# A change to a kernel

A Trainium2 kernel in raw Bass. Each change is traced through the code before it is run; then its result is given, and at the end why.

## The inputs

From the reference program:

~~~python
D_MODEL = 1024
BATCH = 1
SEQ = 512
DEPTH = 1
N_MEM = 256
GDN_HEADS = 8
GDN_DK = 128
GDN_DV = 128
GDN_KW = GDN_HEADS * GDN_DK
GDN_VW = GDN_HEADS * GDN_DV
SHORT_CONV = 4
CHUNK = 64
CONV_CH = D_MODEL
CONV_WIDTH = 31
XATTN_HEADS = 4
XATTN_HD = D_MODEL // XATTN_HEADS
D_FF = 2816
QKV_W = 2 * GDN_KW + GDN_VW
IN_SIZES = (QKV_W, GDN_VW, GDN_HEADS, GDN_HEADS, 2 * CONV_CH, 2 * D_MODEL)
IN_WIDTH = QKV_W + GDN_VW + 2 * GDN_HEADS + 2 * CONV_CH + 2 * D_MODEL
DN_ALPHA = (2 * DEPTH) ** 0.25
DN_BETA = (8 * DEPTH) ** -0.25
LN_EPS = 1e-5
RMS_EPS = 1e-6
_first_inputs = first_inputs
_narrow_inputs = first_inputs
HEAD_DIM = 64
RET_HEADS = 8
NSA_HEADS = 8
NSA_KV_HEADS = 2
NSA_GROUP = NSA_HEADS // NSA_KV_HEADS
D_RET = RET_HEADS * HEAD_DIM
D_NSA = NSA_HEADS * HEAD_DIM
D_MIX = D_RET + D_NSA
D_KV = NSA_KV_HEADS * HEAD_DIM
N_BRANCH = 3
RET_CHUNK = 128
ROPE_THETA = 10000.0
CMP_BLOCK = 32
CMP_STRIDE = 16
CMP_HIDDEN = 256
SLC_BLOCK = 64
SLC_TOPK = 16
EPS = 1e-6
def setup_inputs(seed=0):
    out = dict(first_inputs(seed))
    for name, value in second_inputs(seed + 1).items():
        if name != "x":
            out[name + "_2"] = value
    for name, value in third_inputs(seed + 2).items():
        if name != "x":
            out[name + "_3"] = value
    return out
def setup_inputs(seed=0):
    import zlib
    import numpy as np
    out = dict(_drawn_inputs(seed))
    spreads = {}
    factors = {'b_gate_3': 8.0}
    for name, (base, spread) in spreads.items():
        noise = np.random.default_rng([zlib.crc32(name.encode()), seed]).standard_normal(out[name].shape)
        drawn = base * np.exp(spread * noise) if base else spread * noise
        out[name] = __import__('jax').numpy.asarray(drawn.astype(out[name].dtype))
    for name, factor in factors.items():
        out[name] = (out[name] * factor).astype(out[name].dtype)
    return out
~~~

## The kernel

This version passes the check below. Parts that the changes do not touch are left out, as marked.

~~~python
import numpy as np
import concourse.bass as bass
from concourse import mybir
F32 = mybir.dt.float32
F32R = mybir.dt.float32r
ACT = mybir.ActivationFunctionType
ALU = mybir.AluOpType
AX = mybir.AxisListType
P = 128
T = 512
D = 1024
KC = D // P
NT = T // P
DFF = 2816
FC = DFF // P
N_MEM = 256
ALPHA = 2.0 ** 0.25
LN_EPS = 1e-5
RMS_EPS = 1e-6
# ... lines 20 to 22 left out
CHUNK = 64
# ... lines 24 to 27 left out
HD = 64
# ... lines 29 to 36 left out
MLA_QK = 96
# ... lines 38 to 70 left out
        self.sem, self.base, self.pending, self.times = sem, 0, 0, 1
    def at(self, n):
        return n + self.base
    def n(self, by=1, times=1):
        self.pending += by * times
        return by
# ... lines 77 to 80 left out
        at = (nc.sbuf_base + 63) // 64 * 64
# ... lines 82 to 90 left out
        self.pair = place("pair_scratch", [P, 2 * KC, T], F32, at)
        at += 2 * KC * T * 4
        self.A = place("arena", [P, 56, T], F32, at)
# ... lines 94 to 103 left out
        self.small = place("small", [P, 1184], F32, at)
        at += 1184 * 4
        assert at <= nc.sbuf_usable_end
        self.ps = nc.alloc_psum_tensor("psum", [P, 8, 512], F32)
    def s(self, name):
        if name not in self.signals:
            self.signals[name] = Signal(self.nc.alloc_semaphore(name))
        return self.signals[name]
    def eps(self, value):
        return self.vec("eps", {LN_EPS: 0, RMS_EPS: 1, 1.0: 2, 64 * RMS_EPS: 3}[value])
    def mat(self, name):
        return self.mats[:, MAT[name], :]
    def block_mask(self, name):
        at = BLOCKS.index(name)
# ... lines 118 to 129 left out
    pairs = (n - peeled - 2) // 2
    done = peeled
# ... lines 132 to 140 left out
def stream_load(K, sp, name, between=None):
# ... lines 142 to 159 left out
def stream_split_lo(K, pool, name, after=None, ahead=False):
# ... lines 161 to 174 left out
def stream_act(K, act, name, evac=None, unroll=False, first=None, ahead=False):
# ... lines 176 to 185 left out
def stream_dve(K, dve, name, evac, unroll=False):
    tile_loop(dve, name, lambda t, g, uses, slot, times: evac(t, g, slot, times), unroll)
def three_products(K, out, whi, wlo, xhi, xlo, start, stop):
    K.nc.tensor.matmul(out, whi, xhi, start=start, stop=False)
    K.nc.tensor.matmul(out, whi, xlo, start=False, stop=False)
    return K.nc.tensor.matmul(out, wlo, xhi, start=False, stop=stop)
def stream_pe(K, pe, name, n=T, t0=0, split=False, x=None, ready="x_split", mid=None, peeled=0):
    xhi, xlo = x or (K.xhi, K.xlo)
    free = [K.s("bank_free_0"), K.s("bank_free_1")]
    done = [K.s("first_done"), K.s("tile_done")]
# ... lines 196 to 254 left out
        self.K = K
# ... lines 256 to 258 left out
        K, s = self.K, self.K.s
# ... lines 260 to 267 left out
                act.wait_ge(s("x_back").sem, s("x_back").at(0))
# ... lines 269 to 271 left out
        K, s = self.K, self.K.s
# ... lines 273 to 278 left out
        split_chunks(self.K, dve, 0, own=2)
    def pe(self, pe):
        K, s = self.K, self.K.s
# ... lines 282 to 296 left out
    done, split = K.s("y_hi_done"), K.s("y_split")
# ... lines 298 to 302 left out
def split_chunks(K, dve, unit, n=KC, width=T, x=None, own=KC):
    s, other = K.s("x_hi_done"), K.s("x_hi_act")
    xhi, xlo = x or (K.xhi, K.xlo)
    units = unit if isinstance(unit, list) else [unit + c for c in range(n)]
# ... lines 307 to 319 left out
def cast_chunks(K, act, unit, own, width=T, x=None):
    s = K.s("x_hi_act")
    xhi, xlo = x or (K.xhi, K.xlo)
    units = unit if isinstance(unit, list) else [unit + c for c in range(KC)]
    for c in range(own, KC):
        K.nc.scalar.activation(xhi[:, c, :width], K.A[:, units[c], :width], ACT.Copy).then_inc(s.sem, s.n())
def phase_ffn_in(K, name, weight=0.5, norm=None):
# ... lines 327 to 336 left out
                sp.dma_start(K.small[:, 0:320], K.dram["small"]).then_inc(K.s("loaded").sem, 16)
# ... lines 338 to 382 left out
    whole = n - 4
# ... lines 384 to 440 left out
    def __init__(self, K, last, wait_chunk, squares, scratch, shift_bank, t0=0, alpha=ALPHA):
        self.K, self.last, self.wait_chunk, self.squares, self.t0, self.alpha = K, last, wait_chunk, squares, t0, alpha
# ... lines 443 to 459 left out
        K, s, v = self.K, self.K.s, self.K.nc.vector
# ... lines 461 to 480 left out
        K, s, v = self.K, self.K.s, self.K.nc.vector
# ... lines 482 to 492 left out
        K, s = self.K, self.K.s
# ... lines 494 to 498 left out
        K, s, mm = self.K, self.K.s, self.K.nc.tensor.matmul
# ... lines 500 to 524 left out
        K, s = self.K, self.K.s
# ... lines 526 to 546 left out
    slot, rows = g % 2, slice(8 * half, 8 * half + 8)
# ... lines 548 to 550 left out
    ins = K.nc.scalar.activation(K.whi[:, slot, rows, :], K.raw[:, slot, rows, :], ACT.Copy)
# ... lines 552 to 562 left out
    slot, rows = g % 2, slice(8 * half, 8 * half + 8)
    pool.wait_ge(K.s("hi_ready").sem, g + 1)
    ins = K.nc.gpsimd.tensor_tensor(K.wlo[:, slot, rows, :], K.raw[:, slot, rows, :], K.whi[:, slot, rows, :].bitcast(F32),
                                    ALU.subtract)
# ... lines 567 to 569 left out
    def __init__(self, K, g, b, split=True, hi="x_hi_done", done="x_split"):
        self.hi, self.done = hi, done
        self.K, self.g, self.b, self.split = K, g, b, split
    def act(self, act, chunks=range(KC)):
        K, s = self.K, self.K.s
# ... lines 575 to 581 left out
        K, s, v, early = self.K, self.K.s, self.K.nc.vector, ShiftNorm.EARLY
# ... lines 583 to 595 left out
        K, s = self.K, self.K.s
# ... lines 597 to 601 left out
class ConvNorm:
    MEAN, VAR, SHIFT, FACTOR = 4, 5, 6, 7
# ... lines 604 to 606 left out
        self.K = K
# ... lines 608 to 617 left out
        K, s, mm = self.K, self.K.s, self.K.nc.tensor.matmul
# ... lines 619 to 640 left out
        K, s = self.K, self.K.s
# ... lines 642 to 651 left out
        K, s = self.K, self.K.s
# ... lines 653 to 665 left out
        K, s = self.K, self.K.s
# ... lines 667 to 695 left out
        K, s = self.K, self.K.s
# ... lines 697 to 710 left out
        K, s, v = self.K, self.K.s, self.K.nc.vector
# ... lines 712 to 731 left out
def split_lows(K, pool, first_unit, also=None):
# ... lines 733 to 739 left out
    def __init__(self, K, src, g, b, func=ACT.Identity, split=True):
        self.K, self.src, self.g, self.b, self.func, self.split = K, src, g, b, func, split
    def act(self, act):
        K, s = self.K, self.K.s
# ... lines 744 to 754 left out
        K, s = self.K, self.K.s
# ... lines 756 to 761 left out
def phase_stream(K, label, names, pe=None, act=None, dve=None, load=None, load_next=None, pe_last=None, presplit=None, presplit_to=None, width=T,
                 norm=None, beside=None, shift=None, ahead=False, between=None):
# ... lines 764 to 886 left out
    done, kept, squared = s("long_done"), s("long_kept"), s("squared")
# ... lines 888 to 904 left out
        for n, (c, back) in enumerate(tap_order()):
# ... lines 906 to 961 left out
        for _ in range(7 if t < 12 else 16):
# ... lines 963 to 979 left out
    gates = GdnGates(K)
# ... lines 981 to 985 left out
        self.K, self.by_token, self.a_in, self.b_in = K, K.ps[:, 6, 0:64], K.ps[:, 4, 0:32], K.ps[:, 4, 32:64]
    def f(self, at, n=32):
# ... lines 988 to 993 left out
        step = self.K.s("gates_dve")
# ... lines 995 to 997 left out
        K = self.K
        K.nc.vector.tensor_copy(self.f(AB, 64), self.by_token).then_inc(K.s("ab_copied").sem, K.s("ab_copied").n())
    def pe_start(self, pe):
        K, s = self.K, self.K.s
        pe.wait_ge(s("ab_copied").sem, s("ab_copied").at(0))
        values = self.f(AB, 64).rearrange("p (i x s) -> p s x i", x=GDN_HEADS, s=2)
        for side in range(2):
# ... lines 1005 to 1007 left out
                last = K.nc.tensor.matmul(out[:, r], K.mat("ident")[:, CHUNK * r:CHUNK * r + CHUNK], values[:, side],
                                          start=True, stop=True)
        last.then_inc(s("gates_turned").sem, s("gates_turned").n())
    def dve_first(self, dve):
        K, f, by_head, link, v = self.K, self.f, self.by_head, self.link, self.K.nc.vector
# ... lines 1013 to 1023 left out
        K, f, link, v = self.K, self.f, self.link, self.K.nc.vector
# ... lines 1025 to 1032 left out
        K, f, a = self.K, self.f, self.K.nc.scalar
        done, dve_done = K.s("gates_act"), K.s("gates_dve")
# ... lines 1035 to 1041 left out
        K, f, a = self.K, self.f, self.K.nc.scalar
        done, dve_done = K.s("gates_act"), K.s("gates_dve")
# ... lines 1044 to 1048 left out
        K = self.K
# ... lines 1050 to 1053 left out
def phase_head_norm(K, label, items, scratch, eps=RMS_EPS, after=None, store=False, source=None):
# ... lines 1055 to 1110 left out
    units = K.A[:, at + h - h % 2:at + h - h % 2 + 2, :]
# ... lines 1112 to 1115 left out
SIDES = [slice(0, CHUNK), slice(CHUNK, 2 * CHUNK)]
# ... lines 1117 to 1129 left out
    A, W = K.A, K.pair
# ... lines 1131 to 1149 left out
                nc.gpsimd.tensor_tensor(blocks_of(packed(K, UU, h)), over_blocks(K.block_mask("ident")), blocks_of(small_w(LEVEL, h)),
                                        ALU.subtract).then_inc(s("mat_u").sem, s("mat_u").n())
# ... lines 1152 to 1211 left out
            def products(h):
                if h >= 2:
                    pe.wait_ge(s("mat_mt").sem, s("mat_mt").at(h - 1))
                for n, at in ((2, KK), (3, QQ)):
                    for i in range(NT):
                        for side, rows in enumerate(SIDES):
                            t = half_tile(i, side)
                            last = nc.tensor.matmul(bank(h, n)[rows, piece(i)], A[:, KK + h, t], A[:, at + h, t], start=True, stop=True)
                last.then_inc(s("mat_prod").sem, s("mat_prod").n())
# ... lines 1221 to 1368 left out
def phase_gdn_scan(K):
# ... lines 1370 to 1390 left out
    TURNED = [0, 1, 4, 5, 6, 7]
# ... lines 1392 to 1654 left out
NMAX, SUMS, RSUM = 704, 708, 712
def phase_attention(K, label, heads, p_unit, pt_unit, load=None):
# ... lines 1657 to 1661 left out
    def br(y):
        h, b = groups[y]
        return heads[h]["branches"][b]
    def prob(x):
        return p_unit[0][:, p_unit[1] + x % 4, :]
    def turned(y, mt):
        return pt_unit[0][:, pt_unit[1] + 4 * (y % 2) + mt, :]
# ... lines 1669 to 1671 left out
    def out_bank(h, o):
        return 5 + (len(heads[h]["out"]) * h + o) % 3
    def col(at, x):
        return K.small[:, at + x % 4:at + x % 4 + 1]
    with nc.Block() as block:
# ... lines 1677 to 1724 left out
        def _(dve):
            def before(x):
# ... lines 1727 to 1729 left out
                if br(y)["bias"]:
                    cols, bias = br(y)["bias"](i)
# ... lines 1732 to 1738 left out
            def after(x):
                y, i = items[x]
                w = br(y)["width"](i)
                step = s("att_dve")
                dve.wait_ge(s("att_exp").sem, s("att_exp").at(x + 1))
                nc.vector.reciprocal(col(RSUM, x), col(SUMS, x)).then_inc(step.sem, step.n())
                dve.wait_ge(step.sem, step.base + step.pending)
                if br(y)["gate"]:
                    nc.vector.tensor_tensor(col(RSUM, x), col(RSUM, x), br(y)["gate"](i), ALU.mult).then_inc(step.sem, step.n())
                    dve.wait_ge(step.sem, step.base + step.pending)
                if br(y)["mask"]:
                    last = nc.vector.scalar_tensor_tensor(prob(x)[:, :w], prob(x)[:, :w], col(RSUM, x), br(y)["mask"](i),
                                                          ALU.mult, ALU.mult)
                else:
                    last = nc.vector.tensor_scalar(prob(x)[:, :w], prob(x)[:, :w], col(RSUM, x), None, ALU.mult)
                last.then_inc(s("att_prob").sem, s("att_prob").n())
            def evacuate(y):
                h, b = groups[y]
                if b < len(heads[h]["branches"]) - 1:
                    return
                dve.wait_ge(s("att_pv").sem, s("att_pv").at(y + 1))
                for o, (rows, unit) in enumerate(heads[h]["out"]):
                    if "times" in heads[h]:
                        last = nc.vector.tensor_tensor(A[rows, unit, :], K.ps[rows, out_bank(h, o), :],
                                                       heads[h]["times"], ALU.mult)
                        continue
                    last = nc.vector.tensor_copy(A[rows, unit, :], K.ps[rows, out_bank(h, o), :])
                last.then_inc(s("att_out").sem, s("att_out").n())
# ... lines 1767 to 1781 left out
        def _(act):
            def exponential(x):
# ... lines 1784 to 1788 left out
                nc.scalar.activation(prob(x)[:, :w], K.ps[:, x % 3, :w], ACT.Exp, bias=col(NMAX, x),
                                     accum_out=col(SUMS, x)).then_inc(s("att_exp").sem, s("att_exp").n())
            def copy(x):
                y, i = items[x]
                bl = blocks(y, i)
                act.wait_ge(s("att_turned").sem, s("att_turned").at(x + 1))
                if i == 0 and y >= 2:
                    act.wait_ge(s("att_pv").sem, s("att_pv").at(y - 1))
                w = bl[-1][1]
                at = pt_unit[1] + 4 * (y % 2)
                nc.scalar.activation(pt_unit[0][:w, at:at + len(bl), P * i:P * i + P],
                                     K.ps[:w, 3 + x % 2, :P * len(bl)].rearrange("p (m c) -> p m c", c=P),
                                     ACT.Copy).then_inc(s("att_copied").sem, s("att_copied").n())
# ... lines 1802 to 1810 left out
PMAX, PSUMS, PRSUM = 728, 736, 744
class FillTiles:
    BANK = 7
    STEPS = 2
# ... lines 1815 to 1822 left out
    def load(self, sp):
# ... lines 1824 to 1828 left out
    def products(self, pe, x, part):
        K, s = self.K, self.K.s
        for piece, slot in enumerate(self.slots):
            if slot != (x, part):
                continue
            f, step = piece // self.STEPS, piece % self.STEPS
            g, j = self.first + f // 2, f % 2
            if step == 0:
                if j == 0:
                    pe.wait_ge(s("lo_ready").sem, g + 1)
                if f >= 1:
                    pe.wait_ge(s("fill_taken").sem, s("fill_taken").at(f))
            for k in range(KC // self.STEPS * step, KC // self.STEPS * (step + 1)):
                last = three_products(K, K.ps[:, self.BANK, :], K.whi[:, g % 2, 8 * j + k, :], K.wlo[:, g % 2, 8 * j + k, :],
                                      K.xhi[:, k, :], K.xlo[:, k, :], k == 0, k == KC - 1)
            if step == self.STEPS - 1:
                last.then_inc(s(("first_done", "tile_done")[j]).sem, 1)
# ... lines 1846 to 1857 left out
    def gate(self, dve, x):
        s = self.K.s
        for f in range(self.halves):
            if self.gate_half and self.gated_at[f] == x:
                dve.wait_ge(s("fill_taken").sem, s("fill_taken").at(f + 1))
                self.gate_half(dve, f)
WMAX, WSUM, WRSUM = 768, 784, 800
def phase_attention_pairs(K, label, pairs, p_unit, pt_unit, load=None, fill=None, x_back=False, whole_units=None):
    nc, s = K.nc, K.s
    A = K.A
    items = []
    for c in range(len(pairs)):
        branches = range(len(pairs[c]["branches"]))
# ... lines 1871 to 1888 stand in the diff
        return K.small[:, at + 8 * (items[x][0] % 2):at + 8 * (items[x][0] % 2) + 8]
    def rows_of_eight(ap, x):
        return ap.rearrange("p (u n) -> p u n", n=br(x)["width"](0))
    def by_side(ap, x):
        return ap.rearrange("p s (i n) -> p s i n", i=NT)
    def scored(x):
        return K.ps[:, scores_bank(x):scores_bank(x) + 2, :wide(x) // 2]
    def weighted(x):
        return prob(x)[:, 0, :wide(x)].rearrange("p (s n) -> p s n", s=2)
    def width(x):
        return br(x)["width"](items[x][1])
# ... lines 1900 to 1902 left out
    def prob(x):
        at = p_unit[1] + 2 * (x % 3)
        return p_unit[0][:, at:at + 2, :]
    def turned(x):
        if is_whole(x):
            return A[:, whole_units[items[x][0] % 2]:whole_units[items[x][0] % 2] + 2, :]
        at = pt_unit[1][x % 2]
        return pt_unit[0][:, at:at + 2, :]
# ... lines 1911 to 1918 stand in the diff
        @block.sync
        def _(sp):
            if load:
                load(sp)
            if x_back:
                sp.dma_start(A[:, 0:8, :], K.dram["keep_x"]).then_inc(s("x_back").sem, s("x_back").n(16))
            if fill:
                fill.load(sp)
            if x_back:
                sp.wait_ge(s("x_back").sem, s("x_back").at(16))
# ... lines 1929 to 1933 left out
        def _(pe):
            def scores(x):
                if x >= 2:
                    pe.wait_ge(s("att_exp").sem, s("att_exp").at(x - 1))
# ... lines 1938 to 1945 left out
                w = width(x)
                for side in range(2):
                    q, k = br(x)["scores"](items[x][1], side)
# ... lines 1949 to 1955 stand in the diff
                    p = rows_of_eight(prob(x)[:, 0, :wide(x)], x)
                    for i in range(NT):
                        for side in range(2):
                            last = nc.tensor.transpose(K.ps[:p.shape[2], 4 + side, P * i:P * i + P], p[:, NT * side + i, :], K.mat("ident"))
                    last.then_inc(s("att_turned").sem, s("att_turned").n())
                    return
                for side in range(2):
                    for m, w in blocks(x):
                        last = nc.tensor.transpose(K.ps[:w, 4 + side, P * m:P * m + P], prob(x)[:, side, P * m:P * m + w],
# ... lines 1965 to 1989 stand in the diff
            if fill:
                fill.products(pe, -1, 2)
# ... lines 1992 to 2005 left out
        def _(dve):
            def before(x):
                i, b = items[x][1], scores_bank(x)
                dve.wait_ge(s("att_scores").sem, s("att_scores").at(x + 1))
                if is_whole(x):
                    step, out, peak = s("att_bias"), by_side(scored(x), x), eight(WMAX, x).rearrange("p (s i) -> p s i", s=2)
                    nc.vector.tensor_tensor(out, out, br(x)["bias"], ALU.add).then_inc(step.sem, step.n())
                    dve.wait_ge(step.sem, step.base + step.pending)
                    nc.vector.tensor_reduce(peak, out, AX.X, ALU.max, negate=True).then_inc(step.sem, step.n())
                    dve.wait_ge(step.sem, step.base + step.pending)
                    low = peak.unsqueeze(3).broadcast_to([P, 2, NT, br(x)["width"](0)])
                    nc.vector.tensor_tensor(out, out, low, ALU.add).then_inc(
# ... lines 2018 to 2020 left out
                if br(x)["bias"]:
                    at, bias = br(x)["bias"](i)
                    out = K.ps[:, b:b + 2, at]
                    nc.vector.tensor_tensor(out, out, bias, ALU.add).then_inc(s("att_bias").sem, s("att_bias").n())
# ... lines 2025 to 2083 stand in the diff
                b = scores_bank(x)
                act.wait_ge(s("att_max").sem, s("att_max").at(x + 1))
                if x >= 3:
                    act.wait_ge(s("att_turned").sem, s("att_turned").at(x - 2))
                if is_whole(x):
                    nc.scalar.activation(weighted(x), scored(x), ACT.Exp).then_inc(
                        s("att_exp").sem, s("att_exp").n())
                    return
                w = width(x)
# ... lines 2093 to 2104 stand in the diff
                    return
                bl = blocks(x)
                w = bl[-1][1]
                nc.scalar.activation(turned(x)[:w, :, :P * len(bl)], K.ps[:w, 4:6, :P * len(bl)],
                                     ACT.Copy).then_inc(s("att_copied").sem, s("att_copied").n())
# ... lines 2110 to 2120 left out
def copy_evac(K, unit_of, scale=1.0, func=ACT.Copy, bias=None):
    def act(act, t, g, slot):
        for j in range(2):
            c = 2 * t + j
            unit, f, sc, b = unit_of(c)
            wait_bank(K, act, g, j)
            kw = {"bias": b} if b is not None else {}
            K.nc.scalar.activation(unit, K.ps[:, 2 * slot + j, :unit.shape[-1]], f, scale=sc, **kw).then_inc(*free_bank(K, j))
# ... lines 2129 to 2143 left out
GATE = 0
W2K, W2V = 384, 512
HID, KCMP, VCMP = 768, 1024, 1056
def phase_mla_norms(K):
    nc, s = K.nc, K.s
    sq = K.pair
    with nc.Block() as block:
# ... lines 2151 to 2155 left out
        def _(act):
            for c in range(3):
                nc.scalar.activation(sq[:, c, :], K.A[:, 20 + c, :], ACT.Square).then_inc(s("squared").sem, s("squared").n())
            for i in range(2):
                act.wait_ge(s("var_ready").sem, s("var_ready").at(i + 1))
                nc.scalar.activation(sq[:, 3 + i, :], K.ps[:, 4 + i, :], ACT.Abs_reciprocal_sqrt,
                                     bias=K.eps(RMS_EPS)).then_inc(s("rstd_ready").sem, s("rstd_ready").n())
# ... lines 2163 to 2178 left out
class HeadNorms:
    def __init__(self, K, items, sq, rstd, bank):
        self.K, self.items, self.sq, self.rstd, self.bank = K, items, sq, rstd, bank
    def act(self, act):
# ... lines 2183 to 2188 left out
        for i in range(n):
# ... lines 2190 to 2194 left out
            a.activation(self.rstd[:, i % 2, :], K.ps[:, self.bank + i % 2, :], ACT.Abs_reciprocal_sqrt,
                         bias=K.eps(self.items[i][3])).then_inc(s("norm_rstd").sem, s("norm_rstd").n())
# ... lines 2197 to 2209 left out
def phase_rope(K, label, chunks, matrix, cos, sin, scratch, load=None, rows=P, copies=None, norms=None):
# ... lines 2211 to 2350 left out
def phase_compress(K):
# ... lines 2352 to 2365 left out
    with nc.Block() as block:
# ... lines 2367 to 2396 left out
        def _(act):
# ... lines 2398 to 2405 left out
            nc.scalar.activation(W[:, 3, 0:N_CMP], K.ps[:, 7, 0:N_CMP], ACT.Abs_reciprocal_sqrt,
                                 bias=K.eps(RMS_EPS)).then_inc(s("cmp_rstd").sem, s("cmp_rstd").n())
# ... lines 2408 to 2450 left out
def phase_retention(K):
# ... lines 2452 to 2456 left out
    SIDES = [slice(0, HD), slice(HD, 2 * HD)]
    def scores_bank(x):
        return 2 * (x % 3)
    def weighted(x, side):
        return A[:, WEIGHTED[x % 3] + side, :]
    SQ, RSTD = A[:, 0:2, :], A[:, 2:4, :]
    with nc.Block() as block:
        @block.tensor
        def _(pe):
            def scores(x):
# ... lines 2467 to 2473 left out
            def norm_sum(c):
                pe.wait_ge(s("norm_sq").sem, s("norm_sq").at(c + 1))
                nc.tensor.matmul(K.ps[:, 6 + c % 2, :], K.mat("mean64"), SQ[:, c % 2, :], start=True, stop=True).then_inc(
# ... lines 2477 to 2512 left out
        def _(act):
            for c in range(HEADS // 2):
# ... lines 2515 to 2522 left out
                nc.scalar.activation(RSTD[:, c % 2, :], K.ps[:, 6 + c % 2, :], ACT.Abs_reciprocal_sqrt, bias=K.eps(RMS_EPS)).then_inc(
                    s("norm_rstd").sem, s("norm_rstd").n())
    K.end_block()
def block2(K):
# ... lines 2527 to 2537 left out
                               A[:, 0:2, :], A[:, 2:4, :], 2))
    phase_retention(K)
# ... lines 2540 to 2547 stand in the diff
        return masks[:, at:at + 32 * NT].rearrange("p (i n) -> p i n", n=32)[:, :, :N_CMP].unsqueeze(1).broadcast_to([P, 2, NT, N_CMP])
    def tile_gates(c):
        return K.small[:, GATE:GATE + 24 * NT].rearrange("p (i n) -> p n i", n=24)[:, c:c + 5:4, :]
    SIDES = [slice(0, HD), slice(HD, 2 * HD)]
    pairs = []
    for c in range(4):
        branches = [{
            "scores": lambda i, g, c=c: (A[SIDES[g], 32 + c, P * i:P * i + P], K.small[SIDES[g], KCMP:KCMP + N_CMP]),
            "width": lambda i: N_CMP, "gate": tile_gates(c), "whole": True, "bias": each_tile(0), "mask": each_tile(128),
            "v": lambda m, g: K.small[:N_CMP, VCMP + HD * g:VCMP + HD * g + HD],
        }]
# ... lines 2559 to 2570 stand in the diff
            act.wait_ge(s("fill_gated").sem, s("fill_gated").at(f - 1))
        nc.scalar.activation(A[:, 52 + f % 2, :], bank, ACT.Tanh, scale=0.5)
        return nc.scalar.activation(A[:, units[f], :], bank, ACT.Copy, scale=0.5)
    def make_silu(dve, f):
        z = A[:, units[f], :]
        nc.vector.scalar_tensor_tensor(z, A[:, 52 + f % 2, :], 1.0, z, ALU.add, ALU.mult).then_inc(
            s("fill_gated").sem, s("fill_gated").n())
        dve.wait_ge(s("fill_gated").sem, s("fill_gated").at(f + 1))
        if f >= 4:
            nc.vector.tensor_tensor(A[:, 4 + f, :], A[:, 4 + f, :], z, ALU.mult)
    slots = [((9 * p) // 4, 2) for p in range(16)]
    phase_attention_pairs(K, "nsa", pairs, (A, 16), (A, [48, 50]), load,
                          fill=FillTiles(K, "gates_2", slots, take_gate, make_silu), x_back=True, whole_units=[24, 26])
def phase_mla_in(K):
    nc, s = K.nc, K.s
    A, W = K.A, K.pair
    uq = W[:, 8:11, :].rearrange("p a b -> p (a b)").rearrange("p (k n) -> p k n", k=2)
    ukv = W[:, 11:13, :].rearrange("p a b -> p (a b)")
    with nc.Block() as block:
        @block.sync
        def _(sp):
            sp.dma_start(A[:, 52:54, :], K.dram["rope_3"]).then_inc(s("reloaded").sem, s("reloaded").n(16))
# ... lines 2593 to 2609 left out
        def _(pool):
            lo_ahead(K, pool, "branches_3")
        @block.scalar
        def _(act):
            hi_ahead(K, act, "branches_3")
            for x in range(20):
                act.wait_ge(s("mla_ready").sem, s("mla_ready").at(x + 1))
                rows, unit = (MLA_QK, 8 + x) if x < 8 else (HD, 44 + x - 8) if x < 16 else (P, x)
                nc.scalar.activation(A[:rows, unit, :], K.ps[:rows, x % 4, :], ACT.Copy,
                                     scale=MLA_QK ** -0.5 if x < 8 else 1.0).then_inc(s("mla_taken").sem, s("mla_taken").n())
            act.wait_ge(s("reloaded").sem, s("reloaded").at(16))
    K.end_block()
def phase_branches_out(K):
    nc, s = K.nc, K.s
    A = K.A
    y = K.rounded[44], K.rounded[12]
    shift = ShiftNorm(K, FIRST_TILE["out_3"] + 3, lambda eng, c: eng.wait_ge(s(f"bank_free_{c % 2}").sem, s(f"bank_free_{c % 2}").at(c // 2 + 1)),
# ... lines 2627 to 2645 left out
    def dve(dve, t, g, slot):
        if t == 0:
            dve.wait_ge(s("x_split").sem, s("x_split").at(KC))
        if t >= 4:
            for j in range(2):
# ... lines 2651 to 2653 left out
                nc.vector.scalar_tensor_tensor(A[:, c, :], A[:, c, :], ALPHA, K.ps[:, 2 * slot + j, :], ALU.mult,
                                               ALU.add).then_inc(*free_bank(K, j))
                shift.dve_chunk(dve, c)
            return
        for m in range(4):
# ... lines 2659 to 2663 left out
            if t >= 2:
                dve.wait_ge(s("branch_taken").sem, s("branch_taken").at(4 * t + m + 1))
                nc.vector.tensor_tensor(A[:, c - 8, :], A[:, c - 8, :], A[:, c, :], ALU.add).then_inc(
                    s("y_ready").sem, s("y_ready").n())
                split_ready(K, dve, c - 32, c - 8, y, s("y_ready"), c - 31)
    def act(act, t, g, slot):
        if t >= 4:
            return
        for c in range(24 + 4 * t, 28 + 4 * t):
            nc.scalar.activation(A[:, c, :], A[:, c, :], ACT.Sigmoid).then_inc(s("gate_ready").sem, s("gate_ready").n())
    phase_stream(K, "branches_out", ["branches_3", "out_3"], pe=pe, act=act, dve=dve, presplit=[40, 41, 42, 43, 8, 9, 10, 11],
                 shift=shift, ahead="full")
def block3(K):
    nc, s = K.nc, K.s
    A = K.A
    names = ["out_2", "qk_3", "v_3", "rest_3"]
    mixed = K.rounded[24], K.rounded[32]
# ... lines 2681 to 2685 left out
    def dve(dve, t, g, slot):
        if t >= 4:
            return
        for j in range(2):
            c = 2 * t + j
            wait_bank(K, dve, g, j)
            nc.vector.scalar_tensor_tensor(A[:, c, :], A[:, c, :], 1.0, K.ps[:, 2 * slot + j, :], ALU.mult,
                                           ALU.add).then_inc(*free_bank(K, j))
            split_ready(K, dve, c, c, (K.xhi, K.xlo), s(f"bank_free_{j}"), t + 1)
    def act(act, t, g, slot):
# ... lines 2696 to 2698 left out
        for j in range(2):
            wait_bank(K, act, g, j)
            bank = K.ps[:, 2 * slot + j, :]
            c = 2 * t + j
            if t in (4, 5):
                out = A[:, 16 + 2 * j:18 + 2 * j, 256 * (t - 4):256 * (t - 4) + 256]
                nc.scalar.activation(out, bank.rearrange("p (b n) -> p b n", n=256), ACT.Copy).then_inc(*free_bank(K, j))
            else:
                nc.scalar.activation(A[:, 8 + c, :], bank, ACT.Copy, scale=HD ** -0.5 if t < 2 else 1.0).then_inc(*free_bank(K, j))
# ... lines 2708 to 2713 left out
        sp.wait_ge(s("spilled").sem, s("spilled").at(16))
    phase_stream(K, "in_3", names, pe=pe, act=act, dve=dve, presplit=8, presplit_to=mixed, load=load_bias, load_next=spill_x)
    table = A[:, 40:54, :].rearrange("p a b -> p (a b)").rearrange("p (h j c) -> p h j c", h=HEADS, c=GRID_W)
    SIDES = [slice(0, HD), slice(HD, 2 * HD)]
    pairs = []
# ... lines 2719 to 2725 stand in the diff
    def take_gate(act, c, bank):
        return nc.scalar.activation(A[:, 24 + c, :], bank, ACT.Identity, bias=K.vec("b_gate_3", c))
    slots = [(-1, 2), (-1, 2)] + [(x, part) for x in range(15) for part in range(2)]
    phase_attention_pairs(K, "na", pairs, (A, 0), (A, [6, 54]), fill=FillTiles(K, "gates_3", slots, take_gate))
    phase_mla_norms(K)
    phase_mla_in(K)
    def copies(act):
        for h in range(HEADS):
            nc.scalar.activation(A[HD:MLA_QK, 44 + h, :], A[HD:MLA_QK, 23, :], ACT.Copy)
    phase_rope(K, "rope_3", [23] + list(range(8, 16)), "rope32", A[:MLA_QK, 52, :], A[:MLA_QK, 53, :], K.pair[:, 12:16, :], rows=MLA_QK,
               copies=copies)
    pairs = []
# ... lines 2738 to 2744 stand in the diff
    phase_branches_out(K)
    phase_ffn_in(K, "ffn3_in", 1.0, norm=ShiftedAffine(K, "ln1_g_3", "ln1_b_3"))
    phase_ffn_out(K, "ffn3_out")
def program(nc, dram):
    K = Kernel(nc, dram)
    phase_start(K)
# ... lines 2751 to 2775 left out
def pairs(wa, wb):
# ... lines 2777 to 2854 left out
def kernel(**inputs):
# ... lines 2856 to 2885 left out
    small = np.concatenate([
# ... lines 2887 to 2920 left out
~~~

## The check

Each version is built for the chip and then run in the instruction-level simulator with its race detector on. The run must end, and the outputs must be finite and agree with the reference within bounds. A version can fail by a data race, a semaphore race, a deadlock, NaN or inf, wrong values, a read of memory that it has not written, or a refusal by the build. The simulator fills memory that was never written with NaN and refuses most reads of bytes that still belong to an earlier tile. The race detector takes semaphore waits and drains, with what follows from them, as order. Queue order serves between TensorE's matmuls and transposes, except in the row-tile case below; on another engine it does not order a compute instruction's write after an earlier compute instruction's read, whatever the distance. It also counts as data races, when nothing orders them, two engines on one PSUM bank and 32-partition quadrant, reads included; two matmuls from different row tiles of one tiling mode into one bank and quadrant; and two Pool instructions in which different Q7 cores both read or both write the same 16 partitions, the cores being counted from each operand's start partition. A wait on an engine's compute instruction covers its earlier compute instructions. Most reads of SBUF or PSUM bytes last written under another tensor's name are refused, padding included.

## Change 1, to the kernel above

~~~diff
--- before.py
+++ after.py
@@ -1871,18 +1871,28 @@
         at_once = [b for b in branches if pairs[c]["branches"][b].get("whole")]
         items += [(c, None, b) for b in at_once] + [(c, i, b) for i in range(NT) for b in branches if b not in at_once]
     n = len(items)
-    ends = {}
+    units, unit_of, ends = [], [], {}
     for x, (c, i, b) in enumerate(items):
-        ends[c] = x
+        if not units or i is None or units[-1][0] != (c, i):
+            units.append(((c, i), []))
+        units[-1][1].append(x)
+        unit_of.append(len(units) - 1)
+        ends[c] = len(units) - 1
     SIDES = [slice(0, HD), slice(HD, 2 * HD)]
     def br(x):
         return pairs[items[x][0]]["branches"][items[x][2]]
     def is_whole(x):
         return items[x][1] is None
-    def first_of(x):
-        return items[x][1] == 0 and (x == 0 or items[x - 1][1] is None or items[x - 1][0] != items[x][0])
-    def products(x):
-        return sum(not is_whole(y) for y in range(x + 1))
+    def place_of(x):
+        return units[unit_of[x]][1].index(x)
+    def last_of(u):
+        return units[u][1][-1]
+    def ended_by(x):
+        return unit_of[x] if x >= 0 and last_of(unit_of[x]) == x else None
+    def wholes(x):
+        return sum(is_whole(y) for y in range(x + 1))
+    def scaled_units(u):
+        return sum(key[1] is not None for key, _ in units[:u + 1])
     def wide(x):
         return NT * 2 * br(x)["width"](0)
     def eight(at, x):
@@ -1911,8 +1921,11 @@
     def scores_bank(x):
         return 2 * (x % 2)
     OUTS = 1 if fill else 2
-    def out_bank(c):
-        return 6 + c % OUTS
+    def out_bank(u):
+        return 6 + u % OUTS
+    def of_unit(at, u):
+        wide = 2 * len(units[u][1])
+        return K.small[:, at + wide * (u % (8 // wide)):at + wide * (u % (8 // wide)) + wide]
     def cols(at, x):
         return K.small[:, at + 2 * (x % 4):at + 2 * (x % 4) + 2]
     with nc.Block() as block:
@@ -1949,7 +1962,10 @@
                     last = nc.tensor.matmul(K.ps[:, scores_bank(x) + side, :w], q, k[:, :w], start=True, stop=True)
                 last.then_inc(s("att_scores").sem, s("att_scores").n())
             def turn(x):
-                pe.wait_ge(s("att_prob").sem, s("att_prob").at(x + 1))
+                if is_whole(x):
+                    pe.wait_ge(s("att_prob").sem, s("att_prob").at(wholes(x)))
+                else:
+                    pe.wait_ge(s("att_exp").sem, s("att_exp").at(x + 1))
                 if x >= 1:
                     pe.wait_ge(s("att_copied").sem, s("att_copied").at(x))
                 if is_whole(x):
@@ -1965,25 +1981,27 @@
                                                    K.mat("ident"))
                 last.then_inc(s("att_turned").sem, s("att_turned").n())
             def product(x):
-                c, i, b = items[x]
+                u, place = unit_of[x], place_of(x)
+                bank = out_bank(u)
+                pe.wait_ge(s("att_copied").sem, s("att_copied").at(x + 1))
+                if place == 0 and u >= OUTS:
+                    pe.wait_ge(s("att_out").sem, s("att_out").at(u - OUTS + 1))
                 if is_whole(x):
+                    for side, rows in enumerate(SIDES):
+                        last = nc.tensor.matmul(K.ps[rows, bank, :], br(x)["v"](0, side), turned(x)[:br(x)["width"](0), side, :],
+                                                start=True, stop=True)
+                    last.then_inc(s("att_pv").sem, s("att_pv").n())
                     return
-                pe.wait_ge(s("att_copied").sem, s("att_copied").at(x + 1))
-                if c >= OUTS and first_of(x):
-                    pe.wait_ge(s("att_out").sem, s("att_out").at(c - OUTS + 1))
-                opens = b == min(range(len(pairs[c]["branches"])), key=lambda u: (bool(pairs[c]["branches"][u].get("whole")), u))
-                alone = not any(branch.get("whole") for branch in pairs[c]["branches"])
-                if opens and not alone:
-                    at, branch = whole_units[c % 2], [u for u in pairs[c]["branches"] if u.get("whole")][0]
-                    for side, rows in enumerate(SIDES):
-                        nc.tensor.matmul(K.ps[rows, out_bank(c), P * i:P * i + P], branch["v"](0, side),
-                                         A[:branch["width"](0), at + side, P * i:P * i + P], start=True, stop=False)
                 bl = blocks(x)
                 for m, w in bl:
                     for side, rows in enumerate(SIDES):
-                        last = nc.tensor.matmul(K.ps[rows, out_bank(c), P * i:P * i + P], br(x)["v"](m, side),
-                                                turned(x)[:w, side, P * m:P * m + P], start=alone and opens and m == 0,
-                                                stop=b == len(pairs[c]["branches"]) - 1 and m == bl[-1][0])
+                        last = nc.tensor.matmul(K.ps[rows, bank, P * place:P * place + P], br(x)["v"](m, side),
+                                                turned(x)[:w, side, P * m:P * m + P], start=m == 0, stop=m == bl[-1][0])
+                if x == last_of(u):
+                    pe.wait_ge(s("att_recip").sem, s("att_recip").at(scaled_units(u)))
+                    for y in range(place + 1):
+                        r = of_unit(PRSUM, u)[:, 2 * y:2 * y + 2].unsqueeze(2).broadcast_to([P, 2, HD])
+                        last = nc.tensor.matmul(K.ps[:, bank, P * (2 + y):P * (3 + y)], r, K.mat("ident"), start=True, stop=True)
                 last.then_inc(s("att_pv").sem, s("att_pv").n())
             scores(0)
             scores(1)
@@ -2025,59 +2043,67 @@
                     dve.wait_ge(s("att_bias").sem, s("att_bias").base + s("att_bias").pending)
                 nc.vector.tensor_reduce(cols(PMAX, x), K.ps[:, b:b + 2, :w], AX.X, ALU.max, negate=True).then_inc(
                     s("att_max").sem, s("att_max").n())
-            def after(x):
-                i, step = items[x][1], s("att_dve")
+            step = s("att_dve")
+            def then(ins):
+                ins.then_inc(step.sem, step.n())
+                dve.wait_ge(step.sem, step.base + step.pending)
+            def scale_whole(x):
                 dve.wait_ge(s("att_exp").sem, s("att_exp").at(x + 1))
-                if is_whole(x):
-                    p, r, w = prob(x)[:, 0, :wide(x)], eight(WRSUM, x), br(x)["width"](0)
-                    def then(ins):
-                        ins.then_inc(step.sem, step.n())
-                        dve.wait_ge(step.sem, step.base + step.pending)
-                    then(nc.vector.tensor_reduce(eight(WSUM, x), rows_of_eight(p, x), AX.X, ALU.add))
-                    then(nc.vector.tensor_tensor(by_side(weighted(x), x), by_side(weighted(x), x), br(x)["mask"], ALU.mult))
-                    then(nc.vector.reciprocal(r, eight(WSUM, x)))
-                    pair = r.rearrange("p (s i) -> p s i", s=2)
-                    then(nc.vector.tensor_tensor(pair, pair, br(x)["gate"], ALU.mult))
-                    nc.vector.tensor_tensor(rows_of_eight(p, x), rows_of_eight(p, x), r.unsqueeze(2).broadcast_to([P, 2 * NT, w]),
-                                            ALU.mult).then_inc(s("att_prob").sem, s("att_prob").n())
-                    return
-                w = width(x)
-                nc.vector.reciprocal(cols(PRSUM, x), cols(PSUMS, x)).then_inc(step.sem, step.n())
-                dve.wait_ge(step.sem, step.base + step.pending)
-                if br(x)["gate"]:
-                    nc.vector.tensor_tensor(cols(PRSUM, x), cols(PRSUM, x), br(x)["gate"](i), ALU.mult).then_inc(step.sem, step.n())
-                    dve.wait_ge(step.sem, step.base + step.pending)
-                for side in range(2):
-                    p, r = prob(x)[:, side, :w], cols(PRSUM, x)[:, side:side + 1]
-                    if br(x)["mask"]:
-                        last = nc.vector.scalar_tensor_tensor(p, p, r, br(x)["mask"](i), ALU.mult, ALU.mult)
+                p, r, w = prob(x)[:, 0, :wide(x)], eight(WRSUM, x), br(x)["width"](0)
+                then(nc.vector.tensor_reduce(eight(WSUM, x), rows_of_eight(p, x), AX.X, ALU.add))
+                then(nc.vector.tensor_tensor(by_side(weighted(x), x), by_side(weighted(x), x), br(x)["mask"], ALU.mult))
+                then(nc.vector.reciprocal(r, eight(WSUM, x)))
+                pair = r.rearrange("p (s i) -> p s i", s=2)
+                then(nc.vector.tensor_tensor(pair, pair, br(x)["gate"], ALU.mult))
+                nc.vector.tensor_tensor(rows_of_eight(p, x), rows_of_eight(p, x), r.unsqueeze(2).broadcast_to([P, 2 * NT, w]),
+                                        ALU.mult).then_inc(s("att_prob").sem, s("att_prob").n())
+            def reciprocals(u):
+                (c, i), xs = units[u]
+                dve.wait_ge(s("att_exp").sem, s("att_exp").at(xs[-1] + 1))
+                r = of_unit(PRSUM, u)
+                last = nc.vector.reciprocal(r, of_unit(PSUMS, u))
+                if "gates" in pairs[c]:
+                    then(last)
+                    r = r.rearrange("p (b s) -> p b s", s=2)
+                    last = nc.vector.tensor_tensor(r, r, pairs[c]["gates"](i), ALU.mult)
+                last.then_inc(s("att_recip").sem, s("att_recip").n())
+            def evacuate(u):
+                (c, i), xs = units[u]
+                dve.wait_ge(s("att_pv").sem, s("att_pv").at(xs[-1] + 1))
+                bank, done = K.ps[:, out_bank(u), :], s("att_out")
+                if i is None:
+                    last = nc.vector.tensor_copy(A[:, pairs[c]["out"], :], bank)
+                else:
+                    out = A[:, pairs[c]["out"], P * i:P * i + P]
+                    if len(xs) == 1:
+                        last = nc.vector.tensor_tensor(out, bank[:, 0:P], bank[:, 2 * P:3 * P], ALU.mult)
                     else:
-                        last = nc.vector.tensor_scalar(p, p, r, None, ALU.mult)
-                last.then_inc(s("att_prob").sem, s("att_prob").n())
-            def evacuate(c):
-                dve.wait_ge(s("att_pv").sem, s("att_pv").at(products(ends[c])))
-                out, bank = A[:, pairs[c]["out"], :], K.ps[:, out_bank(c), :]
-                if "times" in pairs[c]:
-                    last = nc.vector.tensor_tensor(out, bank, pairs[c]["times"], ALU.mult)
-                else:
-                    last = nc.vector.tensor_copy(out, bank)
-                last.then_inc(s("att_out").sem, s("att_out").n())
+                        then(nc.vector.tensor_tensor(bank[:, 0:2 * P], bank[:, 0:2 * P], bank[:, 2 * P:4 * P], ALU.mult))
+                        then(nc.vector.tensor_tensor(out, out, bank[:, 0:P], ALU.add))
+                        last = nc.vector.tensor_tensor(out, out, bank[:, P:2 * P], ALU.add)
+                last.then_inc(done.sem, done.n())
+                if u == ends[c] and "times" in pairs[c]:
+                    dve.wait_ge(done.sem, done.base + done.pending)
+                    out = A[:, pairs[c]["out"], :]
+                    nc.vector.tensor_tensor(out, out, pairs[c]["times"], ALU.mult)
             if load:
                 dve.wait_ge(s("reloaded").sem, s("reloaded").at(16))
             before(0)
             before(1)
-            after(0)
+            if is_whole(0):
+                scale_whole(0)
             for x in range(n):
-                if x + 1 < n:
-                    after(x + 1)
                 if x + 2 < n:
                     before(x + 2)
-                c = items[x][0] - 1
-                if c >= 0 and x == ends[c] + OUTS:
-                    evacuate(c)
+                if x + 1 < n and is_whole(x + 1):
+                    scale_whole(x + 1)
+                if ended_by(x) is not None and not is_whole(x):
+                    reciprocals(unit_of[x])
+                if ended_by(x - 1) is not None:
+                    evacuate(unit_of[x - 1])
                 if fill:
                     fill.gate(dve, x)
-            evacuate(len(pairs) - 1)
+            evacuate(unit_of[n - 1])
         @block.scalar
         def _(act):
             def exponential(x):
@@ -2093,12 +2119,12 @@
                 for side in range(2):
                     last = nc.scalar.activation(prob(x)[:, side, :w], K.ps[:, b + side, :w], ACT.Exp,
                                                 bias=cols(PMAX, x)[:, side:side + 1],
-                                                accum_out=cols(PSUMS, x)[:, side:side + 1])
+                                                accum_out=of_unit(PSUMS, unit_of[x])[:, 2 * place_of(x) + side:2 * place_of(x) + side + 1])
                 last.then_inc(s("att_exp").sem, s("att_exp").n())
             def copy(x):
                 act.wait_ge(s("att_turned").sem, s("att_turned").at(x + 1))
-                if x >= 2 and products(x - 2):
-                    act.wait_ge(s("att_pv").sem, s("att_pv").at(products(x - 2)))
+                if x >= 2:
+                    act.wait_ge(s("att_pv").sem, s("att_pv").at(x - 1))
                 if is_whole(x):
                     w = br(x)["width"](0)
                     nc.scalar.activation(turned(x)[:w], K.ps[:w, 4:6, :], ACT.Copy).then_inc(s("att_copied").sem, s("att_copied").n())
@@ -2540,8 +2566,8 @@
     masks = A[:, 46, :]
     def load(sp):
         sp.dma_start(masks[:, 0:384], K.dram["masks_2"]).then_inc(s("reloaded").sem, s("reloaded").n(16))
-    def gate(b, c):
-        return lambda i: K.small[:, GATE + 24 * i + 8 * b + c:GATE + 24 * i + 8 * b + c + 5:4]
+    def gates(c):
+        return lambda i: K.small[:, GATE + 24 * i + 8:GATE + 24 * i + 24].rearrange("p (b n) -> p b n", n=8)[:, :, c:c + 5:4]
     def both(ap):
         return ap.unsqueeze(1).broadcast_to([P, 2, ap.shape[1]])
     def each_tile(at):
@@ -2559,12 +2585,12 @@
         for b in (1, 2):
             branches.append({
                 "scores": lambda i, g, c=c, b=b: (A[SIDES[g], 32 + c, P * i:P * i + P], A[SIDES[g], 41 + b, :]),
-                "width": lambda i: P * (i + 1), "gate": gate(b, c), "mask": None,
+                "width": lambda i: P * (i + 1),
                 "bias": lambda i: (slice(P * i, P * i + P), both(masks[:, 256:384])),
                 "v": lambda m, g, b=b: A[:, 44 + m // 2, 256 * (m % 2) + P * (b - 1) + HD * g:
                                          256 * (m % 2) + P * (b - 1) + HD * g + HD],
             })
-        pairs.append({"out": 12 + c, "times": A[:, 36 + c, :], "branches": branches})
+        pairs.append({"out": 12 + c, "times": A[:, 36 + c, :], "branches": branches, "gates": gates(c)})
     units = [36, 37, 38, 39, 28, 29, 30, 31]
     def take_gate(act, f, bank):
         if f >= 2:
@@ -2719,7 +2745,7 @@
     for c in range(HEADS // 2):
         pairs.append({"out": 40 + c, "branches": [{
             "scores": lambda i, side, c=c: (A[SIDES[side], 8 + c, P * i:P * i + P], A[SIDES[side], 12 + c, :]),
-            "width": lambda i: T, "gate": None, "mask": None,
+            "width": lambda i: T,
             "bias": lambda i, c=c: (slice(0, T), table[:, 2 * c:2 * c + 2, 6 - 2 * i:14 - 2 * i, :].rearrange("p h j c -> p h (j c)")),
             "v": lambda m, side, c=c: A[:, 16 + m, HD * (2 * c + side):HD * (2 * c + side) + HD],
         }]})
@@ -2738,7 +2764,7 @@
     for c in range(HEADS // 2):
         pairs.append({"out": 8 + c, "branches": [{
             "scores": lambda i, side, c=c: (A[:MLA_QK, 8 + 2 * c + side, P * i:P * i + P], A[:MLA_QK, 44 + 2 * c + side, :]),
-            "width": lambda i: T, "gate": None, "mask": None, "bias": None,
+            "width": lambda i: T, "bias": None,
             "v": lambda m, side, c=c: A[:, 16 + m, HD * (2 * c + side):HD * (2 * c + side) + HD],
         }]})
     phase_attention_pairs(K, "mla", pairs, (K.pair, 0), (K.pair, [6, 8]), x_back=True)
~~~

### Trace

1. Hunks in order.
 - Items are grouped into `units`. A whole item is its own unit; the branches of one (c, i) share one.
 - `out_bank(u)` is now per unit. `of_unit` maps `PSUMS` (736..743) and `PRSUM` (744..751) to slots by unit number.
 - `turn` waits `att_exp` for normal items and `att_prob` for whole ones.
 - `product` writes unnormalised products to columns 0..255 of the out bank, then turned reciprocals to columns 256..511 after `att_recip`.
 - DVE: `after` is split into `scale_whole` and `reciprocals`. `evacuate` works per unit, and `before(x + 2)` moves ahead of both.
 - ACT: `accum_out` goes to the `of_unit(PSUMS, ...)` columns. `copy` waits `att_pv` at x - 1.
 - Callers: `gates` replaces `gate`, and the None masks disappear.

2. Numbering for "nsa". Each of the four pairs has one whole item and four tiles with two branches, which makes 9 items and 5 units. Item 0 is unit 0 (whole). Items 1,2 / 3,4 / 5,6 / 7,8 are units 1 to 4. Item 9 is unit 5 (whole), and items 10,11 are unit 6. `ends` is 4, 9, 14, 19, so the last item of pair 0 is item 8.

3. Is the bank reuse ordered? With `fill`, `OUTS` is 1 and bank 6 serves every unit. `product(1)` opens unit 1 and waits `att_out` at 1, which is `evacuate(0)`. DVE does that at x = 1, after `wait_ge(att_pv, at(1))`. Unit 6 opens at item 10 and waits `att_out` at 6, the evacuation of unit 5. Each `evacuate` adds one to `att_out`, so the counts match.

4. Do the start flags destroy partial sums in the bank? Place 0 finishes all its m before place 1 starts, so clearing the bits loses nothing that must still accumulate. The two sides lie on partitions 0..63 and 64..127, which are different quadrants. The reciprocal matmul has start and stop both True and touches separate columns; data remains when bits are cleared. Its stationary operand is [P, 2, HD] with stride 0, giving 128 columns, and the result is r[token, side] along each output row. That is the scale wanted.

5. `att_recip` counts: `scaled_units(1)` is 1, `scaled_units(4)` is 4 and `scaled_units(6)` is 5. DVE adds one per non-whole unit. At x = 2 it runs `reciprocals(1)` after `before(4)`, and PE's `product(2)` waits for 1. `before(4)` needs `scores(4)`. The PE loop is left out. The old `evacuate` at `ends[c] + OUTS` also stood behind `before(x + 2)` while `product` waited for it, so that dependency existed already. Whole items are newly sensitive: `scale_whole(9)` now follows `before(10)`. Whether `turn(9)` stands before `scores(10)` cannot be seen in the printed lines.

6. The evacuation operands. `nc.vector.tensor_tensor(bank[:, 0:2 * P], bank[:, 0:2 * P], bank[:, 2 * P:4 * P], ALU.mult)` takes both tensor inputs from PSUM, and the one-branch form does the same with `bank[:, 2 * P:3 * P]`. The Trainium skill's PSUM page says a VectorE instruction may take at most one tensor input from PSUM; given two, the second reads as zeros and no error is reported. The operand pair is illegal. On the chip every scaled product would become zero, so wrong values follow there. Whether the builder refuses it is not shown.

7. Read-after-write inside `evacuate`: the whole copy into A[:, 12+c, :] increments `att_out` without a wait. The later `then(bank multiply)` waits on a later DVE instruction, which covers it before `out` is read. The `times` multiply waits `done.base + done.pending` first. Its A[:, 36+c] factor is made by `make_silu` for f = c; the slots finish at x = 2, 6, 11 and 15, well before x = 9, 18, 27 and 36. This is ordered in the count, given the omitted `gated_at` follows those slots.

8. `PSUMS` slots. For a two-item unit `wide` is 4 and the slot is `4 * (u % 2)`. Adjacent scaled units 1 and 3: the first exponential of unit 3 is item 5, released by `before(5)` at DVE x = 3. `reciprocals(1)` ran at x = 2, so it is earlier on DVE and covered by `att_max` at 6. Ordered inside a pair.

9. Does that hold across a whole unit? Units 4 and 6 both have u % 2 = 0, hence columns 736..739. Unit 6 starts at item 10, only two items after unit 4's last, item 8. At DVE x = 8 the order is `before(10)`, then `scale_whole(9)`, then `reciprocals(4)`. `exponential(10)` waits `att_max` at 11, which `before(10)` posts, and `att_turned` at 8, which is item 7. Both come without `reciprocals(4)`. ACT then writes 736 and 737 by `accum_out` while DVE may still have to read 736..739 in `nc.vector.reciprocal(r, of_unit(PSUMS, u))`.

10. Could some other chain order it? `scores(10)` needs `att_exp` at 9 only. A `copy(9)` placed before `exponential(10)` would wait `att_turned` at 10, and so `scale_whole(9)`, which still precedes `reciprocals(4)`; its `att_pv` wait is at 8, item 7. Only `att_pv` of item 8 contains `att_recip`, and `copy(10)`, which needs `exponential(10)` first, is the first copy to wait for it. The fill slots near here end at x = 6 (f = 1), whose take has no `fill_gated` wait; the next half ends at 11. Nothing visible closes the write after read. Units 9 and 11 (items 17 and 19) repeat it in the other slot.

11. `PRSUM` in the same spot: `reciprocals(6)` writes at x = 11, after `evacuate(4)` at x = 9 has waited `att_pv` at 9. That buffer is safe. In "na" `wide` is 2 with four slots, and item x + 4 is released by `before(x + 4)` at DVE x + 2, past `reciprocals`. Safe as well.

12. Weighing. Two faults stand: the two-PSUM operands, which give wrong values on the chip and might be refused by the build; and the unordered ACT write against the DVE read of `PSUMS` columns at each pair boundary of "nsa". The race follows from the waits on every schedule and would be reported during the run, before outputs are compared. A build refusal would come sooner but no shown line establishes one. The forecast is a data race, with refusal as the main rival.

Verdict before the run: it fails with a data race (chance of passing: 4 in 100).

### Result

The version was refused by the build.

~~~text
AssertionError: matmul: the stationary operand (lhsT) lowers to [[1184, 128], [1, 2], [0, 64]], which must be a [K, M] pattern with exactly one free dimension (got 3 dims including the partition dim); slice or rearrange lhsT so its free dims merge (the compiler back end: "RHS AP can only have one free dimension")
  line 2608, in block2: phase_attention_pairs(K, "nsa", pairs, (A, 16), (A, [48, 50]), load,
  line 1946, in phase_attention_pairs: @block.tensor
  line 2019, in _: product(x - 1)
  line 2004, in product: last = nc.tensor.matmul(K.ps[:, bank, P * (2 + y):P * (3 + y)], r, K.mat("ident"), start=True, stop=True)
~~~

## Trying a fix

The build refuses the reciprocal matmul in `product`. Its stationary operand `r` takes two columns of `K.small` and repeats each `HD` times: row step 1184 over 128 partitions, then [1, 2] and [0, 64]. Steps 1 and 0 cannot merge, so two free dimensions remain where one is allowed. The line that builds `r` with `broadcast_to([P, 2, HD])` set it off; step 4 accepted it. A repair needs one free dimension: one matmul per side, with one column repeated 64 times and written to that side's partitions, needs no extra buffer. No other printed matmul has this form. The faults of steps 6 and 9 would still stand behind the refusal: two PSUM inputs in `evacuate`, and units 4 and 6 sharing 736..739. They are mended too.

~~~diff
--- before.py
+++ after.py
@@ -1862,5 +1862,5 @@
                 dve.wait_ge(s("fill_taken").sem, s("fill_taken").at(f + 1))
                 self.gate_half(dve, f)
-WMAX, WSUM, WRSUM = 768, 784, 800
+WMAX, WSUM, WRSUM, WPART = 768, 784, 800, 816
 def phase_attention_pairs(K, label, pairs, p_unit, pt_unit, load=None, fill=None, x_back=False, whole_units=None):
     nc, s = K.nc, K.s
@@ -1926,5 +1926,6 @@
     def of_unit(at, u):
         wide = 2 * len(units[u][1])
-        return K.small[:, at + wide * (u % (8 // wide)):at + wide * (u % (8 // wide)) + wide]
+        slot = (scaled_units(u) - 1) % (8 // wide)
+        return K.small[:, at + wide * slot:at + wide * slot + wide]
     def cols(at, x):
         return K.small[:, at + 2 * (x % 4):at + 2 * (x % 4) + 2]
@@ -2001,6 +2002,7 @@
                     pe.wait_ge(s("att_recip").sem, s("att_recip").at(scaled_units(u)))
                     for y in range(place + 1):
-                        r = of_unit(PRSUM, u)[:, 2 * y:2 * y + 2].unsqueeze(2).broadcast_to([P, 2, HD])
-                        last = nc.tensor.matmul(K.ps[:, bank, P * (2 + y):P * (3 + y)], r, K.mat("ident"), start=True, stop=True)
+                        for side, rows in enumerate(SIDES):
+                            r = of_unit(PRSUM, u)[:, 2 * y + side:2 * y + side + 1].broadcast_to([P, HD])
+                            last = nc.tensor.matmul(K.ps[rows, bank, P * (2 + y):P * (3 + y)], r, K.mat("ident"), start=True, stop=True)
                 last.then_inc(s("att_pv").sem, s("att_pv").n())
             scores(0)
@@ -2077,9 +2079,14 @@
                     out = A[:, pairs[c]["out"], P * i:P * i + P]
                     if len(xs) == 1:
-                        last = nc.vector.tensor_tensor(out, bank[:, 0:P], bank[:, 2 * P:3 * P], ALU.mult)
+                        then(nc.vector.tensor_copy(out, bank[:, 2 * P:3 * P]))
+                        last = nc.vector.tensor_tensor(out, bank[:, 0:P], out, ALU.mult)
                     else:
-                        then(nc.vector.tensor_tensor(bank[:, 0:2 * P], bank[:, 0:2 * P], bank[:, 2 * P:4 * P], ALU.mult))
-                        then(nc.vector.tensor_tensor(out, out, bank[:, 0:P], ALU.add))
-                        last = nc.vector.tensor_tensor(out, out, bank[:, P:2 * P], ALU.add)
+                        part = K.small[:, WPART:WPART + P]
+                        for y in range(2):
+                            then(nc.vector.tensor_copy(part, bank[:, P * (2 + y):P * (3 + y)]))
+                            then(nc.vector.tensor_tensor(part, bank[:, P * y:P * (y + 1)], part, ALU.mult))
+                            last = nc.vector.tensor_tensor(out, out, part, ALU.add)
+                            if y == 0:
+                                then(last)
                 last.then_inc(done.sem, done.n())
                 if u == ends[c] and "times" in pairs[c]:
~~~

Each stationary operand becomes one column at step 0. `evacuate` reads one PSUM input per instruction. Counting slots by scaled units gives unit 6 the columns of unit 3, whose reciprocals precede `before(10)`. The new risk is `K.small` columns 816 to 943: they lie between `WRSUM` and `KCMP` inside `HID`, which `WMAX` already overlays, so they are likely dead. The order of the left-out loops could still hide a deadlock. A pass is more likely than not. Chance of passing: 70 in 100.

The patched version passed the check.

The run confirms that the refusal is gone and that the patched version passes; it was not run on a chip. The patch cures the fault for the check. The slot and `evacuate` edits rode along, so neither the race nor the PSUM pair was tested alone. Columns 816 to 943 were a guess at left-out lines, which the pass bears out. It gives up the single matmul for both sides and the joint multiply of two branches.

## Why change 1 failed

The deciding rule comes from the message: the free dimensions of a stationary operand must merge into one. Two of more than one element each merge only if the outer step equals the inner count times the inner step, and here 1 is not 64 × 0. Before the change the scales were applied to `prob(x)` by VectorE, and `product` took plain `v` slices as stationary operands, so no broadcast reached that place.

On a chip. The build refuses this version, so no program exists and nothing reaches a chip.

The trace in hindsight. Step 4 went wrong. It describes the operand as "[P, 2, HD] with stride 0, giving 128 columns" and tests only the arithmetic, assuming that any 128-element pattern may be stationary. Step 12 then says of a refusal that "no shown line establishes one"; the line that builds `r` does, once the message's rule is known.

Step 7 places the last `times` multiply at x = 36. The loop ends at x = 35, and `evacuate(unit_of[n - 1])` follows it; the order found is unaffected.

The faults of steps 6 and 9 were never run by themselves, since the build stopped first. No printed wait orders the `PSUMS` reuse of steps 9 and 10, but step 12 goes too far with "on every schedule". If the left-out loops put `product(8)` before `turn(9)` and `copy(9)` before `exponential(10)`, the `att_turned` wait of `copy(9)` would order it, so that fault rests on left-out lines. In the patched version units 4 and 6 no longer share columns: `scaled_units(u)` is 4 for unit 4 and 5 for unit 6, hence different slots. The two PSUM inputs of step 6 are gone as well: `evacuate` first copies the reciprocals to SBUF, into `out` or `part`. That pair breaks the rule of the Trainium skill's PSUM page whether or not the check would have reported it.

To carry over. When a change feeds a broadcast or sliced view to a matmul as its stationary operand, write out its [step, count] pairs and check that the free dimensions merge into one; a correct element count does not show it.
